# A change to a kernel

A Trainium2 kernel in Tile for eight cores. Each change is traced through the code before it is run; then its result is given, and at the end why.

## The inputs

From the reference program:

~~~python
D_MODEL = 1024
BATCH = 1
SEQ = 1024
DEPTH = 1
DEC_BATCH = 1
DEC_SEQ = 1024
PAST_LEN = 128
HEAD_DIM = 64
A_GROUPS = ((128, 1), (512, 4), (2048, 16))
A_HEADS_PER_GROUP = 4
A_HEADS = A_HEADS_PER_GROUP * len(A_GROUPS)
A_WIDTH = A_HEADS * HEAD_DIM
A_OUT = A_HEADS_PER_GROUP * HEAD_DIM
A_QBLOCK = 64
B_HEADS = 8
B_WIDTH = B_HEADS * HEAD_DIM
GRID_W = 64
NA_ROWS = 8
NA_COLS = 16
NA_QROWS = 8
NA_QCOLS = 16
ROPE_THETA = 500000.0
ROPE_DIMS = HEAD_DIM // 4
D_FF = 4 * D_MODEL
IN_COLS = 3 * A_WIDTH + 3 * B_WIDTH + 2 * D_MODEL
LN_EPS = 1e-5
DEEPNORM_ALPHA = (2.0 * DEPTH) ** 0.25
DEEPNORM_BETA = (8.0 * DEPTH) ** -0.25
NEG_INF = -1e30
kernel_name = "hybrid_dilated_neighbourhood_encoder"
_drawn_inputs = setup_float32
def setup_float32(seed: int = 0) -> dict:
    key = jax.random.key(0)
    ks = jax.random.split(key, 16)
    def nrm(k, shape, scale):
        return jax.random.normal(k, shape, jnp.float32) * scale
    return {
        'x_prompt': nrm(ks[0], (BATCH, SEQ, D_MODEL), 1.0),
        'x_sample': nrm(ks[1], (DEC_BATCH, DEC_SEQ, D_MODEL), 1.0),
        'w_in': nrm(ks[2], (DEPTH, D_MODEL, IN_COLS), D_MODEL ** -0.5),
        'b_gate': nrm(ks[3], (DEPTH, 2, D_MODEL), 0.1),
        'w_branch_a': nrm(ks[4], (DEPTH, A_OUT, D_MODEL), A_OUT ** -0.5),
        'w_branch_b': nrm(ks[5], (DEPTH, B_WIDTH, D_MODEL), B_WIDTH ** -0.5),
        'w_out': nrm(ks[6], (DEPTH, D_MODEL, D_MODEL), DEEPNORM_BETA * D_MODEL ** -0.5),
        'rel_pos_bias': nrm(ks[7], (DEPTH, B_HEADS, 2 * NA_ROWS - 1, 2 * NA_COLS - 1), 0.1),
        'ln1_g': 1.0 + nrm(ks[8], (DEPTH, D_MODEL), 0.02),
        'ln1_b': nrm(ks[9], (DEPTH, D_MODEL), 0.02),
        'w_ff1': nrm(ks[10], (DEPTH, D_MODEL, D_FF), D_MODEL ** -0.5),
        'b_ff1': nrm(ks[11], (DEPTH, D_FF), 0.02),
        'w_ff2': nrm(ks[12], (DEPTH, D_FF, D_MODEL), DEEPNORM_BETA * D_FF ** -0.5),
        'b_ff2': nrm(ks[13], (DEPTH, D_MODEL), 0.02),
        'ln2_g': 1.0 + nrm(ks[14], (DEPTH, D_MODEL), 0.02),
        'ln2_b': nrm(ks[15], (DEPTH, D_MODEL), 0.02),
    }
def setup_float32(seed=0):
    import zlib
    import numpy as np
    out = dict(_drawn_inputs(seed))
    spreads = {}
    factors = {'b_gate': 25.655,
     'rel_pos_bias': 8.0,
     'ln1_g': 7.681,
     'ln1_b': 7.326,
     'b_ff1': 19.572,
     'b_ff2': 120.487,
     'ln2_g': 24.19,
     'ln2_b': 23.892}
    for name, (base, spread) in spreads.items():
        noise = np.random.default_rng([zlib.crc32(name.encode()), seed]).standard_normal(out[name].shape)
        drawn = base * np.exp(spread * noise) if base else spread * noise
        out[name] = jnp.asarray(drawn.astype(out[name].dtype))
    for name, factor in factors.items():
        out[name] = (out[name] * factor).astype(out[name].dtype)
    return out
def setup_inputs():
    return {k: jnp.asarray(v).astype(jnp.bfloat16) for k, v in setup_float32(0).items()}
~~~

## The kernel

This version passes the check below.

~~~python
import numpy as np
import concourse.bass as bass
from concourse import mybir
from concourse.kernels.custom_comms.operand import get_peer_info
from concourse.libnrt import PhysicalAddress, logical_to_physical_core_id
BF = mybir.dt.bfloat16
F32 = mybir.dt.float32
ACT = mybir.ActivationFunctionType
ALU = mybir.AluOpType
NEG = -1e30
ALPHA = 2.0 ** 0.25
EPS = 1e-5
RG = [list(range(8))]
PW = 48
FA = 102
def input_shard_spec():
    return {}
def _np_bf16(a):
    import ml_dtypes
    return np.ascontiguousarray(np.asarray(a, dtype=np.float32).astype(ml_dtypes.bfloat16))
CCOLS = [(0, 23), (8, 31), (24, 31), (40, 24)]
CLO = [8, 0, 0, 0]
def _consts():
    half = 8
    inv = 500000.0 ** (-np.arange(half, dtype=np.float64) / half)
    ang = np.arange(1024, dtype=np.float64)[None, :] * inv[:, None]
    C = np.concatenate([np.cos(ang), np.cos(ang)], 0)
    S = np.concatenate([-np.sin(ang), np.sin(ang)], 0)
    rope = np.concatenate([C, S], 1)
    ident = np.eye(128)
    p = np.arange(128)[:, None]
    kk = np.arange(256)[None, :]
    m0 = np.where(np.abs(kk - 64 - p) <= 64, 0, NEG)
    m1a = np.where(np.abs(kk - p) <= 64, 0, NEG)
    m1b = np.where(np.abs(kk - 128 - p) <= 64, 0, NEG)
    k1 = np.arange(128)[None, :]
    m2 = np.where((k1 % 2) == (p % 2), 0, NEG)
    small = np.concatenate([ident, m0, m1a, m1b, m2, ident[::-1]], 1)
    mb = []
    for Rr in range(2):
        for Cc in range(4):
            r = 8 * Rr + p // 16
            c = 16 * Cc + p % 16
            c0, n = CCOLS[Cc]
            kr = (4 * Rr + np.arange(12))[None, :, None]
            kc = (c0 + np.arange(n))[None, None, :]
            wr = np.clip(r - 4, 0, 8)[:, :, None]
            wc = np.clip(c - 8, 0, 48)[:, :, None]
            ok = (kr >= wr) & (kr < wr + 8) & (kc >= wc) & (kc < wc + 16)
            mb.append(np.where(ok, 0, NEG).reshape(128, -1))
    maskb = np.concatenate(mb, 1)
    return _np_bf16(rope), _np_bf16(small), _np_bf16(maskb)
def kernel(tc, ins, outs):
    nc = tc.nc
    rope_c, small_c, maskb_c = _consts()
    rope_d = nc.inline_tensor(rope_c, name="rope_c")
    small_d = nc.inline_tensor(small_c, name="small_c")
    maskb_d = nc.inline_tensor(maskb_c, name="maskb_c")
    TB = maskb_c.shape[1]
    win = ins["w_in"][0].rearrange("(k p) f -> p k f", p=128)
    stgA = nc.dram_tensor("stgA", [1024, FA], F32)
    stgB = nc.dram_tensor("stgB", [1024, 128], BF)
    vbd = nc.dram_tensor("vbd", [1024, 192], BF)
    rpbd = nc.dram_tensor("rpbd", [2, 24 * PW], BF)
    from contextlib import ExitStack
    es = ExitStack()
    with es:
        P = es.enter_context(tc.tile_pool(name="persist", bufs=1))
        PS = es.enter_context(tc.tile_pool(name="ps", bufs=1, space=bass.MemoryType.PSUM))
        def ps_mm(shape, dt=F32):
            return PS.tile(shape, dt, tag="mm", name="mm", bufs=3)
        def ps_s(shape, dt=F32):
            return PS.tile(shape, dt, tag="s", name="s", bufs=2)
        def ps_t(shape, dt=BF):
            return PS.tile(shape, dt, tag="t", name="t", bufs=3)
        def ps_v(shape, dt=F32):
            return PS.tile(shape, dt, tag="t", name="t", bufs=3)
        small = P.tile([128, 1152], BF, name="small")
        xown = P.tile([128, 2, 1024], BF, name="xown")
        vecs = P.tile([128, 64], F32, name="vecs")
        hb = P.tile([128, 16], F32, name="hb")
        halfc = P.tile([128, 1], F32, name="halfc")
        nc.gpsimd.memset(halfc[:], -0.5)
        x1T = P.tile([128, 8, 256], BF, name="x1T")
        ident = small[:, 0:128]
        m0 = small[:, 128:384]
        m1 = [small[:, 384:640], small[:, 640:896]]
        m2 = small[:, 896:1024]
        J = small[:, 1024:1152]
        M = es.enter_context(tc.tile_pool(name="mid", bufs=1))
        KB = 1024
        wout = M.tile([128, 8, 1024], BF, name="wout", offset=0)
        mergedT = M.tile([128, 8, 256], BF, name="mergedT", offset=16 * KB)
        wbr = M.tile([128, 6, 1024], BF, name="wbr", offset=20 * KB)
        attnT = M.tile([128, 6, 256], BF, name="attnT", offset=32 * KB)
        sg = M.tile([128, 8, 512], BF, name="sg", offset=35 * KB)
        E = ExitStack()
        EP = E.enter_context(tc.tile_pool(name="early", bufs=1))
        WX = E.enter_context(tc.tile_pool(name="wgx", bufs=1))
        E1 = ExitStack()
        EA = E1.enter_context(tc.tile_pool(name="early1", bufs=1, side="right"))
        xT = EA.tile([128, 8, 1024], BF, name="xT")
        wqkv = EA.tile([128, 8, 960], BF, name="wqkv")
        rope = EA.tile([128, 2048], BF, name="rope")
        maskb = EA.tile([128, TB], BF, name="maskb")
        Eb = EA.tile([128, 2, 16 * PW], BF, name="Eb")
        Er = EA.tile([128, 2, 16 * PW], BF, name="Er")
        rp = EA.tile([2, 24, PW], BF, name="rp")
        vBn = EA.tile([128, 8, 192], BF, name="vBn")
        xoT = EP.tile([128, 8, 256], BF, name="xoT")
        Tb = EP.tile([128, 2, TB], BF, name="Tb")
        vecr = EP.tile([64, 128], BF, name="vecr")
        q01 = EP.tile([128, 1024], BF, name="q01")
        kz = [EP.tile([128, 1024], BF, tag=f"u{g}", name=f"kz{g}", bufs=1) for g in range(2)]
        q2 = EP.tile([128, 1024], BF, name="q2")
        k2 = EP.tile([128, 1024], BF, name="k2")
        qB = EP.tile([128, 1024], BF, name="qB")
        kBz = [EP.tile([128, 1024], BF, name=f"kBz{h}") for h in range(2)]
        nc.gpsimd.memset(kz[0][64:128, :], 0.0)
        nc.gpsimd.memset(kz[1][0:64, :], 0.0)
        nc.gpsimd.memset(q2[64:128, :], 0.0)
        nc.gpsimd.memset(k2[64:128, :], 0.0)
        nc.gpsimd.memset(kBz[0][64:128, :], 0.0)
        nc.gpsimd.memset(kBz[1][0:64, :], 0.0)
        vg0 = EP.tile([128, 9, 64], BF, name="vg0")
        vg1 = EP.tile([128, 8, 64], BF, name="vg1")
        vg2 = EP.tile([128, 8, 64], BF, name="vg2")
        vB = [EP.tile([128, 128], BF, name=f"vB{i}") for i in range(16)]
        oA = [EP.tile([128, 8, 34], F32, name=f"oA{g}") for g in range(3)]
        oB = EP.tile([128, 8, 128], BF, name="oB")
        got = {}
        def et(shape, dt, tag, bufs=2):
            return EP.tile(shape, dt, tag=tag, name=tag, bufs=bufs)
        es.enter_context(tc.manual_schedule(engines={mybir.EngineType.SP, mybir.EngineType.PE, mybir.EngineType.DVE, mybir.EngineType.Activation}))
        warm = EP.tile([128, 512], BF, name="warm")
        nc.vector.memset(warm[:], 0.0)
        pws = [ps_s([128, 512]) for _ in range(2)]
        for n in range(13):
            nc.tensor.matmul(pws[n > 6][:], warm[:, 0:128], warm[:], start=True, stop=True)
        woken = EP.tile([128, 1], F32, name="woken")
        nc.vector.memset(rp[:], 0.0)
        nc.vector.memset(rope[:, 0:1024], 1.0)
        nc.vector.memset(rope[:, 1024:2048], 0.0)
        pid = nc.partition_id()
        j = pid % 4
        nc.gpsimd.dma_start(rp[:, 4:19, 8:39], ins["rel_pos_bias"][0, bass.ds(j * 2, 2), :, :])
        nc.gpsimd.dma_start(rpbd[:, :], rp[:].rearrange("h a b -> h (a b)"))
        def ldx(*bounds):
            with tc.If(pid < 4) as br:
                for lo, hi in zip(bounds, bounds[1:]):
                    nc.sync.dma_start_transpose(out=xT[:, :, lo:hi], in_=ins["x_prompt"][0, lo:hi, :])
            with br.Else():
                for lo, hi in zip(bounds, bounds[1:]):
                    nc.sync.dma_start_transpose(out=xT[:, :, lo:hi], in_=ins["x_sample"][0, lo:hi, :])
        def ldq(a, off, n, step, w, eng=nc.sync):
            for i in range(n):
                eng.dma_start(wqkv[:, :, a + i * w:a + (i + 1) * w], win[:, :, bass.ds(j * w + off + i * step, w)])
        if True:
            ldq(0, 0, 2, 256, 64)
            nc.scalar.copy(woken[:], pws[0][:, 0:1])
            ldq(128, 768, 2, 256, 64, nc.scalar)
            ldx(0, 256)
            ldx(256, 384, 512)
            ldq(256, 512, 2, 768, 64)
            ldq(768, 2048, 1, 256, 64)
            ldq(832, 3328, 1, 512, 128)
            for p0 in (0, 64):
                nc.sync.dma_start(rope[p0:p0 + 16, :], rope_d[:, :])
            ldx(512, 768, 1024)
            ldq(640, 1536, 1, 256, 64)
            nc.sync.dma_start(small[:], small_d[:, :])
            ldq(704, 1792, 1, 256, 64)
            ldq(384, 2304, 2, 512, 128)
            for s, nm in enumerate(("x_prompt", "x_sample")):
                nc.sync.dma_start_transpose(out=xoT[:, :, s * 128:(s + 1) * 128], in_=ins[nm][0, bass.ds(pid * 128, 128), :])
            nc.sync.dma_start(vecr[0:16, :], ins["b_gate"][0].rearrange("g (k p) -> (g k) p", p=128))
            nc.sync.dma_start(vecr[16:24, :], ins["ln1_g"][0].rearrange("(k p) -> k p", p=128))
            nc.sync.dma_start(vecr[24:32, :], ins["ln1_b"][0].rearrange("(k p) -> k p", p=128))
            nc.sync.dma_start(vecr[32:64, :], ins["b_ff1"][0].rearrange("(k p) -> k p", p=128))
            nc.sync.dma_start(maskb[:], maskb_d[:, :])
            for h in range(2):
                src = bass.AP(rpbd, h * 24 * PW, [[PW, 8], [1, 16], [1, 16 * PW]])
                nc.sync.dma_start(Er[:, h, :], src)
            wg = [WX.tile([128, 2048], BF, name=f"wg{k}", offset=k * 4 * KB) for k in range(8)]
            def ldg(*ks):
                for k in ks:
                    nc.sync.dma_start(wg[k][:], win[:, k, 3840:5888])
            ldg(0)
        def proj1(hf, jobs, parts=((0, 512),)):
            pss = [ps_mm([128, 512]) for _ in jobs]
            for c, (lo, w) in enumerate(parts):
                for ps, (a, evac) in zip(pss, jobs):
                    for k in range(8):
                        nc.tensor.matmul(ps[:, lo:lo + w], wqkv[:, k, a:a + 128], xT[:, k, hf * 512 + lo:hf * 512 + lo + w],
                                         start=(k == 0), stop=(k == 7))
                        if k == 4:
                            flush()
                    if c == len(parts) - 1:
                        evac(ps, hf)
        pend = []
        spq = []
        filling = []
        exchanged = []
        def flush():
            while pend:
                pend.pop(0)[1]()
        SWAP = list(range(8, 16)) + list(range(8)) + list(range(16, 32))
        def rope_evac(dsts):
            def f(ps, hf):
                sl = slice(hf * 512, (hf + 1) * 512)
                raw = EA.tile([128, 512], BF, tag="raw", name="raw", bufs=2)
                nc.scalar.copy(raw[:], ps[:])
                rot = EA.tile([128, 512], BF, tag="t2", name="t2", bufs=1)
                t1 = EA.tile([128, 512], BF, tag="t1", name="t1", bufs=2)
                def both():
                    nc.vector.tensor_mul(rot[:], rot[:], rope[:, 1024 + hf * 512:1024 + (hf + 1) * 512])
                def put(p0, n, dst, d0):
                    nc.vector.tensor_add(dst[d0:d0 + n, sl], t1[p0:p0 + n, :], rot[p0:p0 + n, :])
                e1 = nc.vector if filling else nc.gpsimd
                work = [lambda: nc.vector.stream_shuffle(rot[:], raw[:], SWAP),
                        lambda: e1.tensor_mul(t1[:], raw[:], rope[:, hf * 512:(hf + 1) * 512]), both]
                work += [lambda d=d: put(*d) for d in dsts]
                for i, w in enumerate(work):
                    pend.append([-2 * i, w])
            return f
        def kB_evac(ps, hf):
            hs = slice(hf * 512, (hf + 1) * 512)
            nc.scalar.copy(kBz[0][0:64, hs], ps[0:64, :])
            nc.scalar.copy(kBz[1][64:128, hs], ps[64:128, :])
        ev01 = [(0, rope_evac([(0, 128, q01, 0)])), (128, rope_evac([(0, 64, kz[0], 0), (64, 64, kz[1], 64)])),
                (256, rope_evac([(0, 64, q2, 0), (64, 64, k2, 0)]))]
        def vB_part(groups):
            for t2 in groups:
                psv = ps_mm([128, 2, 192])
                for t in range(2):
                    for k in range(8):
                        nc.tensor.matmul(psv[:, t, :], xT[:, k, (t2 * 2 + t) * 128:(t2 * 2 + t + 1) * 128],
                                         wqkv[:, k, 768:960], start=(k == 0), stop=(k == 7))
                        if k % 4 == 3:
                            yield 400
                (nc.vector.tensor_copy if filling else nc.scalar.copy)(vBn[:, t2 * 2:t2 * 2 + 2, :], psv[:])
        proj1(0, ev01[0:2], ((0, 256), (256, 128), (384, 128)))
        proj1(0, ev01[2:3])
        for n, _ in enumerate(vB_part((0, 1))):
            if n == 2:
                flush()
        proj1(1, ev01[0:1], ((0, 256), (256, 256)))
        proj1(1, ev01[1:2])
        def vchunk(ps_ap, lhs, a, n):
            for k in range(8):
                nc.tensor.matmul(ps_ap, lhs(k), wqkv[:, k, a:a + n], start=(k == 0), stop=(k == 7))
        psv = ps_mm([128, 8, 64])
        for i in range(1, 8):
            o = 64 + 128 * (i - 1)
            vchunk(psv[:, i, :], lambda k: xT[:, k, o:o + 128], 640, 64)
            if i == 4:
                flush()
        nc.scalar.copy(vg0[:, 1:8, :], psv[:, 1:8, :])
        psv = ps_mm([64, 2, 64])
        for i, o in ((0, 0), (1, 960)):
            vchunk(psv[:, i, :], lambda k: xT[:, k, o:o + 64], 640, 64)
        nc.scalar.copy(vg0[0:64, 0:9:8, :], psv[:])
        filling.append(True)
        def f_v(dst, view, a):
            psv = ps_mm([128, 8, 64])
            for i in range(8):
                for k in range(8):
                    nc.tensor.matmul(psv[:, i, :], view(i, k), wqkv[:, k, a:a + 64], start=(k == 0), stop=(k == 7))
                    if k % 4 == 3:
                        yield 140
            nc.vector.tensor_copy(dst[:], psv[:])
        def f_proj(a, evac, side=None, hfs=(0, 1)):
            for hf in hfs:
                ps = ps_mm([128, 512])
                for k in range(8):
                    nc.tensor.matmul(ps[:], wqkv[:, k, a:a + 128], xT[:, k, hf * 512:(hf + 1) * 512],
                                     start=(k == 0), stop=(k == 7))
                    yield 263
                    if side is not None and k % 4 == 3:
                        next(side, None)
                        yield 200
                evac(ps, hf)
        def q_evac(ps, hf):
            for Cc in range(4):
                nc.scalar.copy(qB[:, (hf * 4 + Cc) * 128:(hf * 4 + Cc + 1) * 128].rearrange("p (r c) -> p r c", c=16),
                               ps[:].rearrange("p (r c) -> p r c", c=64)[:, :, 16 * Cc:16 * Cc + 16])
        def f_vB():
            yield from vB_part((2, 3))
            nc.sync.dma_start(vbd[:, :].rearrange("(t p) f -> p t f", p=128), vBn[:])
            spq.append(lambda: ldg(1))
            spq.append(lambda: nc.sync.dma_start(vg2[:], vbd[:, 0:64].rearrange("(m r) f -> m r f", r=8)))
            spq.extend(lambda k=k: ldg(k) for k in (2, 3))
            def gather(eng, a, Cc):
                c0, n = CCOLS[Cc]
                eng.dma_start(vB[a * 4 + Cc][0:4 * n, :],
                              vbd[:, :].rearrange("(r c) f -> r c f", c=64)[4 * a:4 * a + 4, c0:c0 + n, 64:192])
            for a in range(4):
                for Cc in (0, 2):
                    gather(nc.gpsimd, a, Cc)
            spq.append(lambda: [gather(nc.sync, 0, Cc) for Cc in (1, 3)])
            for a in range(4):
                spq.append(lambda a=a: ldg(4 + a))
            for a in range(1, 4):
                spq.append(lambda a=a: [gather(nc.sync, a, Cc) for Cc in (1, 3)])
            spq.append(lambda: nc.sync.dma_start(wbr[:, 0:2, :], ins["w_branch_a"][0].rearrange("(k p) f -> p k f", p=128)))
            spq.append(lambda: nc.sync.dma_start(wbr[:, 2:6, :], ins["w_branch_b"][0].rearrange("(k p) f -> p k f", p=128)))
            for s, nm in enumerate(("x_prompt", "x_sample")):
                spq.append(lambda s=s, nm=nm: nc.sync.dma_start(xown[:, s, :], ins[nm][0, bass.ds(pid * 128, 128), :]))
        offs = {}
        off = 0
        for Rr in range(2):
            for Cc in range(4):
                offs[(Rr, Cc)] = off
                off += 12 * CCOLS[Cc][1]
        def f_bias():
            for h in range(2):
                for q in range(2):
                    ps = ps_mm([128, 8 * PW])
                    nc.tensor.matmul(ps[:], J, Er[:, h, q * 8 * PW:(q + 1) * 8 * PW], start=True, stop=True)
                    nc.scalar.mul(Eb[:, h, q * 8 * PW:(q + 1) * 8 * PW], ps[:], 8.0)
                    yield
            for Rr in range(2):
                for Cc in range(4):
                    c0, n = CCOLS[Cc]
                    off = offs[(Rr, Cc)]
                    for h in range(2):
                        ev = Eb[:, h, :].rearrange("p (a b) -> p a b", b=PW)
                        ev = ev[:, 4 - 4 * Rr:16 - 4 * Rr, CLO[Cc]:CLO[Cc] + n]
                        nc.gpsimd.tensor_add(Tb[:, h, off:off + 12 * n].rearrange("p (a b) -> p a b", b=n), ev,
                                             maskb[:, off:off + 12 * n].rearrange("p (a b) -> p a b", b=n))
        tg = [EP.tile([128, 8, 64], BF, name=f"tg{g}") for g in range(3)]
        def combine():
            rA = got["A"]
            st = rA[:].bitcast(BF).rearrange("p r (g f) -> p r g f", f=68)
            stf = rA[:].rearrange("p r (g f) -> p r g f", f=34)
            cf = EP.tile([128, 8, 3], F32, name="cf")
            mm_ = EP.tile([128, 8], F32, name="mmx")
            nc.vector.tensor_copy(cf[:], stf[:, :, :, 32])
            nc.vector.tensor_reduce(mm_[:], cf[:], mybir.AxisListType.X, ALU.min)
            nc.vector.tensor_sub(cf[:], mm_[:].unsqueeze(2).to_broadcast([128, 8, 3]), cf[:])
            nc.scalar.activation(cf[:], cf[:], ACT.Exp)
            dn = EP.tile([128, 8, 3], F32, name="dn")
            nc.vector.tensor_mul(dn[:], cf[:], stf[:, :, :, 33])
            ds_ = EP.tile([128, 8], F32, name="ds_")
            nc.vector.tensor_reduce(ds_[:], dn[:], mybir.AxisListType.X, ALU.add)
            nc.vector.reciprocal(ds_[:], ds_[:])
            nc.vector.tensor_mul(cf[:], cf[:], ds_[:].unsqueeze(2).to_broadcast([128, 8, 3]))
            for g in range(3):
                nc.vector.tensor_mul(tg[g][:], st[:, :, g, 0:64], cf[:, :, g].unsqueeze(2).to_broadcast([128, 8, 64]))
            nc.vector.tensor_add(tg[0][:], tg[0][:], tg[1][:])
            nc.vector.tensor_add(tg[0][:], tg[0][:], tg[2][:])
        def transposes_A():
            for s in range(2):
                pt = ps_s([128, 2, 128], BF)
                for k in range(2):
                    nc.tensor.transpose(pt[:, k, :], tg[0][:, 4 * s + 2 * k:4 * s + 2 * k + 2, :].rearrange("p a b -> p (a b)"), ident)
                nc.scalar.mul(attnT[:, 0:2, s * 128:(s + 1) * 128], pt[:], 0.5)
        def transposes_B():
            rB = got["B"]
            for s in range(2):
                pt = ps_t([128, 4, 128], BF)
                for k in range(4):
                    got["trB"] = nc.tensor.transpose(pt[:, k, :], rB[:, 4 * s + k, :], ident).ins.name
                nc.vector.tensor_scalar(attnT[:, 2:6, s * 128:(s + 1) * 128], pt[:], 0.5, None, ALU.mult)
        def f_xo():
            pvv = ps_t([128, 64], BF)
            nc.tensor.transpose(pvv[:], vecr[:], ident[0:64, 0:64])
            nc.vector.tensor_copy(vecs[:], pvv[:])
            nc.vector.tensor_scalar(hb[:], vecs[:, 0:16], 0.5, None, ALU.mult)
            yield 70
        def f_gates():
            for f in range(8):
                if f == 7:
                    transposes_A()
                ps = ps_mm([128, 512])
                for g in range(2):
                    if f == 7 and g == 1:
                        assert exchanged
                        transposes_B()
                    for k in range(8):
                        nc.tensor.matmul(ps[:, g * 256:(g + 1) * 256], wg[k][:, g * 1024 + f * 128:g * 1024 + (f + 1) * 128],
                                         xoT[:, k, :], start=(k == 0), stop=(k == 7))
                        if k % 2 == 1:
                            yield 270
                def tanh(f=f, ps=ps):
                    for g in range(2):
                        nc.scalar.activation(sg[:, f, g * 256:(g + 1) * 256], ps[:, g * 256:(g + 1) * 256], ACT.Tanh,
                                             bias=hb[:, g * 8 + f:g * 8 + f + 1], scale=0.5)
                pend.append([1, tanh])
                if f == 4:
                    combine()
        bias = f_bias()
        fillers = [
            ("vB", f_vB()),
            ("vg1", f_v(vg1, lambda i, k: xT[:, k, :].rearrange("p (s r) -> p r s", r=4)[:, i // 2, 128 * (i % 2):128 * (i % 2) + 128], 704)),
            ("qk2", f_proj(256, ev01[2][1], None, (1,))),
            ("xo", f_xo()),
            ("qB", f_proj(384, q_evac, bias)),
            ("kB", f_proj(512, kB_evac, bias)),
            ("gates", f_gates()),
        ]
        done = set()
        seen = set()
        credit = [0.0]
        def step():
            name, gen = fillers[0]
            try:
                c = next(gen)
                for p in pend:
                    p[0] += 1
                for p in [p for p in pend if p[0] > 3]:
                    pend.remove(p)
                    p[1]()
                return c
            except StopIteration:
                done.add(name)
                fillers.pop(0)
                return 0
        def fill(ns):
            credit[0] += ns
            while fillers and credit[0] > 0:
                credit[0] -= step()
        def require(*names):
            if all(n in seen for n in names):
                return
            seen.update(names)
            while not all(n in done for n in names):
                step()
            flush()
        turn = [0]
        def block(q, k, mask, nk, chunks, fin, den, byd=False):
            c = {}
            def s1():
                turn[0] += den is None
                ps = (ps_mm if den is None and turn[0] % 3 == 0 else ps_s)([128, nk])
                nc.tensor.matmul(ps[:], q(), k(), start=True, stop=True)
                st = ps
                negm = et([128, 1], F32, "negm", 4)[:, 0:1] if den is None else den[0]
                nc.vector.tensor_tensor_reduce(out=st[:, 0:nk], in0=ps[:], in1=mask, scale=-0.125, scalar=3e38,
                                               op0=ALU.add, op1=ALU.min, accum_out=negm)
                pb = EA.tile([128, 256], BF, tag="pbA", name="pbA", bufs=5) if byd else et([128, 384], BF, "pb", 3)
                d = et([128, 1], F32, "den", 4)[:, 0:1] if den is None else den[1]
                nc.scalar.activation(pb[:, 0:nk], st[:, 0:nk], ACT.Exp, scale=-1.0, bias=negm, accum_out=d)
                c["pb"], c["d"] = pb, d
            def s2():
                pb = c["pb"]
                if byd:
                    c["ptb"] = EA.tile([128, 2, 128], BF, tag="ptbA", name="ptbA", bufs=5)
                    nc.sync.dma_start_transpose(out=c["ptb"][:], in_=pb[:])
                    return
                pt = ps_t([128, 3, 128], BF)
                ptb = et([128, 3, 128], BF, "ptb", 3)
                cpy = nc.vector.tensor_copy
                o = 0
                for ci, (n, v) in enumerate(chunks):
                    nc.tensor.transpose(pt[0:n, ci, :], pb[:, o:o + n], ident)
                    o += n
                if all(ch[0] == chunks[0][0] for ch in chunks):
                    n = chunks[0][0]
                    cpy(ptb[0:n, 0:len(chunks), :], pt[0:n, 0:len(chunks), :])
                else:
                    for ci, (n, v) in enumerate(chunks):
                        cpy(ptb[0:n, ci, :], pt[0:n, ci, :])
                c["ptb"] = ptb
            def s3():
                pv = ps_v([128, 64])
                for ci, (n, v) in enumerate(chunks):
                    nc.tensor.matmul(pv[:], c["ptb"][0:n, ci, :], v, start=(ci == 0), stop=(ci == len(chunks) - 1))
                fin(pv, c["d"])
            return s1, s2, s3, byd
        left = [8, 8, 8]
        def finA(g, i):
            def f(pv, d):
                nc.scalar.copy(oA[g][:, i, 0:32].bitcast(BF), pv[:])
                left[g] -= 1
                if left[g] == 0:
                    if g == 0:
                        nc.gpsimd.dma_start(stAv[0].rearrange("(b p) f -> p b f", p=128), oA[0][:])
                    elif g == 1:
                        for h in range(2):
                            nc.sync.dma_start(stAv[1][512 * h:512 * h + 512, :].rearrange("(p r) f -> p r f", r=4),
                                                oA[1][:].rearrange("p (r h) f -> p h r f", h=2)[:, h])
                    else:
                        nc.sync.dma_start(stAv[2].rearrange("(p i) f -> p i f", i=8), oA[2][:])
                        exchange_A()
            return f
        def exchange_A():
            rA = got["A"] = EP.tile([128, 8, FA], F32, tag="u0", name="rA", bufs=1)
            with tc.collective(replica_groups=RG, shared_outs=[rA[:]], sems=1) as cc:
                (recv,) = cc.sems
                inc = cc.remote_dma_broadcast_einops(rA[:], stgA[:, :], remote_sem=recv, rearrange="R (S p) f -> S p R f")
                cc.wait_inc(recv, inc, acquire=[rA[:]])
        def stA(g, i):
            return (oA[g][:, i, 32:33], oA[g][:, i, 33:34])
        def finB(i, h):
            def f(pv, d):
                rc = et([128, 1], F32, "rc", 4)
                nc.vector.reciprocal(rc[:], d)
                nc.scalar.mul(oB[:, i, 64 * h:64 * h + 64], pv[:], rc[:, 0:1])
                if h == 1:
                    Rr, Cc = i // 4, i % 4
                    dst = stgB[:, :].rearrange("(r c) f -> r c f", c=64)[8 * Rr:8 * Rr + 8, 16 * Cc:16 * Cc + 16, :]
                    nc.sync.dma_start(dst, oB[:, i, :])
            return f
        stAv = [stgA[:, g * 34:(g + 1) * 34] for g in range(3)]
        q1v = q01[:].rearrange("p (s r) -> p r s", r=4)
        k1v = kz[1][:].rearrange("p (s r) -> p r s", r=4)
        q2v = q2[:].rearrange("p (m r) -> p r m", r=8)
        k2v = k2[:].rearrange("p (m r) -> p r m", r=8)
        qBv = qB[:].rearrange("p (b q) -> p b q", q=128)
        kBv = [kBz[h][:].rearrange("p (r c) -> p r c", c=64) for h in range(2)]
        jobs = []
        for i in range(8):
            lo, hi = max(0, 128 * i - 64), min(1024, 128 * i + 192)
            ch = [(64 if c in (0, 8) else 128, vg0[0:64 if c in (0, 8) else 128, c, :]) for c in (i, i + 1)]
            mo = lo - (128 * i - 64)
            jobs.append(((), block(lambda i=i: q01[:, 128 * i:128 * i + 128], lambda lo=lo, hi=hi: kz[0][:, lo:hi],
                                   m0[:, mo:mo + hi - lo], hi - lo, ch, finA(0, i), stA(0, i), i in (1, 2, 3, 4, 5)), 670))
        for i in range(8):
            r, h = i // 2, i % 2
            jobs.append((("vg1",) if i < 7 else ("vg1", "qk2"), block(lambda r=r, h=h: q1v[:, r, 128 * h:128 * h + 128], lambda r=r: k1v[:, r, :], m1[h], 256,
                                         [(128, vg1[:, 2 * r, :]), (128, vg1[:, 2 * r + 1, :])], finA(1, i), stA(1, i)), 670))
        for i in range(8):
            jobs.append((("vB", "qk2"), block(lambda i=i: q2v[:, i, :], lambda i=i: k2v[:, i, :], m2, 128,
                                               [(128, vg2[:, i, :])], finA(2, i), stA(2, i)), 670))
        for Rr in range(2):
            for Cc in range(4):
                c0, n = CCOLS[Cc]
                i = Rr * 4 + Cc
                for h in range(2):
                    o = offs[(Rr, Cc)]
                    ch = [(4 * n, vB[(Rr + a) * 4 + Cc][0:4 * n, 64 * h:64 * h + 64]) for a in range(3)]
                    jobs.append((("vB", "qB", "kB", "xo"),
                                 block(lambda h=h, i=i: qBv[:, i, :],
                                       lambda h=h, Rr=Rr, c0=c0, n=n: kBv[h][:, 4 * Rr:4 * Rr + 12, c0:c0 + n],
                                       Tb[:, h, o:o + 12 * n], 12 * n, ch, finB(i, h), None), 430))
        def ldf(k, h, eng):
            return eng.dma_start(wff1[k][:, h * 2048:(h + 1) * 2048], ins["w_ff1"][0, k * 128:(k + 1) * 128, h * 2048:(h + 1) * 2048])
        e1_open = True
        N = len(jobs)
        late = {}
        for i, jb in enumerate(jobs):
            late.setdefault(i + (7 if jb[1][3] else 3), []).append(jb[1][2])
        for i in range(N + 3):
            w = jobs[min(i, N - 1)][2]
            if i < N:
                require(*jobs[i][0])
                if i == 24:
                    while len(spq) > 4:
                        spq.pop(0)()
                if i >= 24 and e1_open:
                    e1_open = False
                    for _ in range(4):
                        step()
                    E1.close()
                    F1C = ExitStack()
                    F1 = F1C.enter_context(tc.tile_pool(name="ff1", bufs=1, side="right", reuse_waits="tile"))
                    wff1 = [F1.tile([128, 4096], BF, name=f"wff1_{k}") for k in range(8)]
                if i in (31, 34):
                    h = slice(0, 4) if i == 31 else slice(4, 8)
                    nc.scalar.dma_start(wout[:, h, :], ins["w_out"][0].rearrange("(k p) f -> p k f", p=128)[:, h, :])
                jobs[i][1][0]()
                if jobs[i][1][3]:
                    jobs[i][1][1]()
                for _ in range(min(len(spq), 2 if i > 5 else 0)):
                    spq.pop(0)()
            fill(w / 2)
            if 0 <= i - 2 < N and not jobs[i - 2][1][3]:
                jobs[i - 2][1][1]()
            fill(w / 2)
            for s3 in late.get(i, ()):
                s3()
        rB = got["B"] = EP.tile([128, 8, 128], BF, tag="u1", name="rB", bufs=1)
        with tc.collective(replica_groups=RG, shared_outs=[rB[:]], sems=1) as cc:
            (recv,) = cc.sems
            inc = cc.remote_dma_broadcast_einops(rB[:], stgB[:, :], remote_sem=recv, rearrange="R (S p) f -> S p R f")
            cc.wait_inc(recv, inc, acquire=[rB[:]])
        exchanged.append(True)
        require("gates")
        flush()
        for h in range(2):
            for k in range(8):
                d = ldf(k, h, nc.sync)
                if h == 0 and k == 0:
                    tc.add_manual_dep(d.ins, got["trB"], mybir.DependencyInfo(mybir.DependencyClass.Sync, mybir.DependencyReason.DATA),
                                      reason="the exchange goes first")
        tms = [P.tile([128, 256], BF, name=f"tm{i}") for i in range(2)]
        tms += [M.tile([128, 256], BF, name=f"tm{2 + i}", offset=43 * KB + 512 * i) for i in range(2)]
        def branch(s, f):
            ps = (ps_mm if f % 2 else ps_s)([128, 256])
            fs = slice(f * 128, (f + 1) * 128)
            ts = slice(s * 128, (s + 1) * 128)
            for k in range(2):
                nc.tensor.matmul(ps[:, 0:128], wbr[:, k, fs], attnT[:, k, ts], start=(k == 0), stop=(k == 1))
            for k in range(2, 6):
                nc.tensor.matmul(ps[:, 128:256], wbr[:, k, fs], attnT[:, k, ts], start=(k == 2), stop=(k == 5))
            tm = tms[(8 * s + f) % 4]
            nc.vector.scalar_tensor_tensor(tm[:].rearrange("p (g t) -> p g t", g=2), sg[:, f, :].rearrange("p (g s t) -> p s g t", g=2, s=2)[:, s],
                                           1.0, ps[:].rearrange("p (g t) -> p g t", g=2), ALU.add, ALU.mult)
            nc.gpsimd.tensor_add(mergedT[:, f, ts], tm[:, 0:128], tm[:, 128:256])
        for f in range(8):
            branch(0, f)
        for f in range(4):
            branch(1, f)
        E.close()
        L = es.enter_context(tc.tile_pool(name="late", bufs=1, reuse_waits="tile"))
        wff2 = [L.tile([128, 4, 1024], BF, name=f"wff2_{k}") for k in range(8)]
        gb = L.tile([128, 5, 1024], BF, name="gb")
        z = [L.tile([128, 1024], F32, name=f"z{s}") for s in range(2)]
        xh = [L.tile([128, 1024], BF, name=f"xh{s}") for s in range(2)]
        def lt(shape, dt, tag, bufs=2):
            return L.tile(shape, dt, tag=tag, name=tag, bufs=bufs)
        for q in range(8):
            nc.sync.dma_start(wff2[q][:], ins["w_ff2"][0, q * 512:(q + 1) * 512, :].rearrange("(k p) f -> p k f", p=128))
        for i, nm in enumerate(["ln1_g", "ln1_b", "b_ff2", "ln2_g", "ln2_b"]):
            nc.sync.dma_start(gb[:, i, :], ins[nm][0:1, :].to_broadcast([128, 1024]))
        def ln_stats(stt):
            mv = lt([128, 2], F32, "mv")
            nc.vector.bn_aggr(mv[:], stt[:].rearrange("p a b -> p (a b)"))
            rs = lt([128, 1], F32, "rs")
            nc.vector.tensor_scalar(rs[:], mv[:, 1:2], EPS, None, ALU.add)
            nc.gpsimd.tensor_tensor(rs[:], rs[:], halfc[:], ALU.pow)
            return mv, rs
        stts = [lt([128, 3, 6], F32, f"stt{s}", 1) for s in range(2)]
        lnv = {}
        def wo(s, h, mid=None):
            for i, c0, n in ([(0, 0, 512)], [(1, 512, 256), (2, 768, 256)])[h]:
                ps = ps_mm([128, n])
                hs = slice(c0, c0 + n)
                for k in range(8):
                    nc.tensor.matmul(ps[:], mergedT[:, k, s * 128:(s + 1) * 128], wout[:, k, hs], start=(k == 0), stop=(k == 7))
                if i == 1 and mid is not None:
                    mid()
                nc.vector.scalar_tensor_tensor(z[s][:, hs], xown[:, s, hs], ALPHA, ps[:], ALU.mult, ALU.add)
                if s == 0:
                    nc.vector.bn_stats(stts[s][:, i, :], z[s][:, hs])
                elif i == 2:
                    for i, c0, n in ((0, 0, 512), (1, 512, 256), (2, 768, 256)):
                        nc.vector.bn_stats(stts[s][:, i, :], z[s][:, c0:c0 + n])
            if h == 1:
                lnv[s] = ln_stats(stts[s])
        def norm(s):
            mv, rs = lnv[s]
            if s == 1:
                nc.vector.tensor_scalar(xh[s][:], z[s][:], mv[:, 0:1], rs[:, 0:1], ALU.subtract, ALU.mult)
                return
            nm = lt([128, 1], F32, "nm")
            nc.vector.scalar_tensor_tensor(nm[:], mv[:, 0:1], -1.0, rs[:], ALU.mult, ALU.mult)
            nc.vector.tensor_scalar(xh[s][:, 0:512], z[s][:, 0:512], mv[:, 0:1], rs[:, 0:1], ALU.subtract, ALU.mult)
            nc.scalar.activation(xh[s][:, 512:1024], z[s][:, 512:1024], ACT.Identity, bias=nm[:, 0:1], scale=rs[:, 0:1])
        def x1t(s):
            onA = (2, 5, 7) if s == 0 else (3, 6)
            lst = [[k for k in range(8) if k not in onA], list(onA)]
            pts = [ps_t([128, len(q), 128], BF) for q in lst]
            loc = {k: pts[i][:, q.index(k), :] for i, q in enumerate(lst) for k in q}
            for k in range(8):
                nc.tensor.transpose(loc[k], xh[s][:, k * 128:(k + 1) * 128], ident)
            for k in range(8):
                if k in onA:
                    nc.scalar.activation(x1T[:, k, s * 128:(s + 1) * 128], loc[k], ACT.Identity, bias=vecs[:, 24 + k:25 + k], scale=vecs[:, 16 + k:17 + k])
                else:
                    nc.vector.tensor_scalar(x1T[:, k, s * 128:(s + 1) * 128], loc[k], vecs[:, 16 + k:17 + k], vecs[:, 24 + k:25 + k], ALU.mult, ALU.add)
        def ff1(f, t0, n):
            ps = ps_mm([128, n])
            for k in range(8):
                nc.tensor.matmul(ps[:], wff1[k][:, f * 128:(f + 1) * 128], x1T[:, k, t0:t0 + n], start=(k == 0), stop=(k == 7))
            rl = lt([128, 256], BF, "rl", 3)
            nc.scalar.activation(rl[:, 0:n], ps[:], ACT.Relu, bias=vecs[:, 32 + f:33 + f])
            (nc.gpsimd if n == 128 and t0 == 0 else nc.vector).tensor_mul(hidT[:, f, t0:t0 + n], rl[:, 0:n], rl[:, 0:n])
        wo(0, 0)
        for f in range(4, 8):
            branch(1, f)
        wo(0, 1)
        norm(0)
        wo(1, 0)
        wo(1, 1, lambda: x1t(0))
        hidT = M.tile([128, 32, 256], BF, name="hidT", offset=20 * KB)
        xr = [M.tile([128, 1024], F32, name=f"xr{s}", offset=(36 + 4 * s) * KB) for s in range(2)]
        NF = 12
        norm(1)
        for f in range(NF):
            if f == NF - 4:
                x1t(1)
            ff1(f, 0, 128)
        for f in range(NF):
            ff1(f, 128, 128)
        for f in range(NF, 32):
            ff1(f, 0, 256)
        nc.vector.scalar_tensor_tensor(gb[:, 1, :], gb[:, 1, :], ALPHA, gb[:, 2, :], ALU.mult, ALU.add)
        nc.gpsimd.tensor_mul(xr[0][:], xh[0][:], gb[:, 0, :])
        nc.vector.scalar_tensor_tensor(xr[0][:], xr[0][:], ALPHA, gb[:, 1, :], ALU.mult, ALU.add)
        F1C.close()
        GP = es.enter_context(tc.tile_pool(name="gat", bufs=1, side="right", reuse_waits="tile"))
        gat = [GP.tile([128, 8, 1024], BF, name=f"gat{s}") for s in range(2)]
        gbs = {1: gb, 2: M.tile([128, 5, 512], BF, name="gbh", offset=0), 4: M.tile([128, 5, 256], BF, name="gbq", offset=5 * KB)}
        xq = M.tile([128, 1024], BF, name="xq", offset=8 * KB)
        stq = [M.tile([128, 6, 6], F32, name=f"stq{i}", offset=10 * KB + 512 * i) for i in range(2)]
        stc = [M.tile([128, 2, 6], F32, name=f"stc{i}", offset=11 * KB + 128 * i) for i in range(2)]
        stx = [M.tile([128, 2, 4, 6], F32, name=f"stx{i}", offset=12 * KB + 512 * i) for i in range(2)]
        blk = M.tile([128, 4, 6], F32, name="blk", offset=13 * KB)
        G = M.tile([128, 128], F32, name="G", offset=14 * KB)
        epsc = M.tile([128, 1], F32, name="epsc", offset=13 * KB + 512)
        nc.gpsimd.memset(epsc[:], EPS)
        nc.gpsimd.memset(blk[:], 0.0)
        for q in range(4):
            nc.gpsimd.memset(blk[32 * q:32 * q + 32, q, :], 1.0)
        nc.gpsimd.tensor_add(G[:, 0:64], ident[:, 0:64], ident[:, 64:128])
        nc.gpsimd.tensor_add(G[:, 96:128], G[:, 0:32], G[:, 32:64])
        for q in range(3):
            nc.gpsimd.tensor_copy(G[:, 32 * q:32 * q + 32], G[:, 96:128])
        xrd = M.tile([128, 256], BF, name="xrd", offset=15 * KB + 512)
        GROUPS = [(0, 32, 4, 0), (32, 32, 4, 256), (64, 64, 2, 512)]
        for nq in (2, 4):
            T, W = 128 // nq, 1024 // nq
            for q in range(nq):
                nc.vector.tensor_copy(gbs[nq][T * q:T * q + T, :, :], gb[T * q:T * q + T, :, W * q:W * q + W])
        for t0, T, nq, o in GROUPS:
            W = 1024 // nq
            for q in range(nq):
                nc.sync.dma_start(xq[T * q:T * q + T, o:o + W], xh[1][t0:t0 + T, W * q:W * q + W])
        for t0, T, nq, o in GROUPS:
            cs = slice(o, o + 1024 // nq)
            nc.gpsimd.tensor_mul(xr[1][:, cs], xq[:, cs], gbs[nq][:, 0, :])
            nc.vector.scalar_tensor_tensor(xrd[:] if t0 == 32 else xr[1][:, cs], xr[1][:, cs], ALPHA, gbs[nq][:, 1, :], ALU.mult, ALU.add)
        with tc.collective(replica_groups=RG, shared_outs=[gat[0][:], gat[1][:]], sems=5) as cc:
            def send(i, pieces, acq):
                recv = cc.sems[i]
                for arm in tc.SwitchCoreId([mybir.EngineType.Pool], n=128):
                    rank = arm.logical % 8
                    base = arm.logical - rank
                    phys = [PhysicalAddress.from_phys(logical_to_physical_core_id(base + r, 0)) for r in range(8)]
                    peer = [get_peer_info(phys[r], phys[0]) for r in range(8)]
                    if rank == 0:
                        if i == 0:
                            cc.wait_entry_barrier(synchronizes=[])
                        cc.wait_inc(recv, sum(bin(peer[r].peer_dma_mask).count("1") for r in range(1, 8)), acquire=[acq])
                    else:
                        me = peer[rank]
                        cc.remote_dma_fused([bass.RemoteDMATransfer(dma_engine_mask=me.peer_dma_mask, pieces=[
                            ([bass.Src(src)], [bass.Dst(dst[:, rank, :], rid=me.peer_routing_id, pnc=me.peer_pid, write_sem=recv.sem)])
                            for src, dst in pieces])])
            def stats2(mv):
                sd = lt([128, 1], F32, "sd")
                nc.scalar.activation(sd[:], mv[:, 1:2], ACT.Sqrt, bias=epsc[:, 0:1])
                return sd
            def out_ln(s, mv, zs, cols, gq, src=None):
                sd = stats2(mv)
                rs = lt([128, 1], F32, "rs")
                for j, (a, n) in enumerate(cols):
                    hs = slice(zs + a, zs + a + n)
                    nc.vector.scalar_tensor_tensor(z[s][:, hs], z[s][:, hs] if src is None else src, mv[:, 0:1], gq[:, 3, a:a + n], ALU.subtract, ALU.mult)
                    if j == 0:
                        nc.vector.reciprocal(rs[:], sd[:])
                    nc.vector.scalar_tensor_tensor(xh[s][:, hs], z[s][:, hs], rs[:, 0:1], gq[:, 4, a:a + n], ALU.mult, ALU.add)
            for c0, n in ((0, 512), (512, 384), (896, 128)):
                ps = ps_mm([128, n])
                for f in range(32):
                    nc.tensor.matmul(ps[:], hidT[:, f, 0:128], wff2[f // 4][:, f % 4, c0:c0 + n], start=(f == 0), stop=(f == 31))
                nc.vector.tensor_add(z[0][:, c0:c0 + n], ps[:], xr[0][:, c0:c0 + n])
                w = 256 if c0 == 0 else 128
                for q in range(n // w):
                    nc.vector.bn_stats(stq[0][:, (q if c0 == 0 else c0 // 128 - 2 + q), :], z[0][:, c0 + q * w:c0 + (q + 1) * w])
            mv = lt([128, 2], F32, "mv")
            nc.vector.bn_aggr(mv[:], stq[0][:].rearrange("p a b -> p (a b)"))
            out_ln(0, mv, 0, [(0, 512), (512, 512)], gb)
            for h in range(2):
                hs = slice(512 * h, 512 * h + 512)
                send(h, [(xh[0][:, hs], gat[0][:, :, hs])], gat[0][:, :, hs])
                nc.scalar.dma_start(outs[0][0, 0:128, hs], xh[0][:, hs], cond=pid < 1)
                nc.sync.dma_start(outs[0][0, 128:1024, hs].rearrange("(r p) f -> p r f", p=128), gat[0][:, 1:8, hs], cond=pid < 1)
            def ff2(t0, T, nq, o, c0, n, mid=None, at=20):
                W = 1024 // nq
                ps = ps_mm([128, n])
                if t0 == 32:
                    for q in range(nq):
                        nc.tensor.matmul(ps[T * q:T * q + T, :], ident[:, T * q:T * q + T], xrd[:], start=True, stop=False)
                for f in range(32):
                    if f == at and mid is not None:
                        mid()
                    for q in range(nq):
                        nc.tensor.matmul(ps[T * q:T * q + T, :], hidT[:, f, 128 + t0:128 + t0 + T],
                                         wff2[f // 4][:, f % 4, W * q + c0:W * q + c0 + n], start=(f == 0 and t0 != 32), stop=(f == 31))
                if t0 == 32:
                    return ps[:]
                zs = slice(o + c0, o + c0 + n)
                nc.vector.tensor_add(z[1][:, zs], ps[:], xr[1][:, zs])
                return z[1][:, zs]
            def finish(t0, T, nq, o, mv, src=None):
                W = 1024 // nq
                out_ln(1, mv, o, [(0, W)], gbs[nq], src)
                send({0: 2, 64: 3, 32: 4}[t0], [(xh[1][T * q:T * q + T, o:o + W], gat[1][t0:t0 + T, :, W * q:W * q + W]) for q in range(nq)], gat[1][t0:t0 + T, :, :])
                for q in range(nq):
                    eng = nc.sync if q % 2 == 0 else nc.scalar
                    eng.dma_start(outs[1][0, t0:t0 + T, W * q:W * q + W], xh[1][T * q:T * q + T, o:o + W], cond=pid < 1)
                nc.sync.dma_start(outs[1][0, 128:1024, :].rearrange("(r p) f -> p r f", p=128)[t0:t0 + T], gat[1][t0:t0 + T, 1:8, :], cond=pid < 1)
            def share(j, i, pst):
                nc.tensor.matmul(pst[:, 24 * i:24 * i + 24], G[:], stx[j][:, i, :, :].rearrange("p a b -> p (a b)"), start=True, stop=True)
            def quarter(j, mid=None):
                zz = ff2(*GROUPS[j], 0, 256, mid)
                nc.vector.bn_stats(stc[j][:, 0, :], zz)
                nc.vector.tensor_mul(stx[j][:, 0, :, :], blk[:], stc[j][:, 0:1, :].to_broadcast([128, 4, 6]))
                return zz
            def close(j, src):
                pst = ps_v([128, 24])
                share(j, 0, pst)
                mv = lt([128, 2], F32, "mv")
                nc.vector.bn_aggr(mv[:], pst[:])
                finish(*GROUPS[j], mv, src)
            quarter(0)
            st = stq[1]
            for i, (c0, n) in enumerate(((0, 384), (384, 128))):
                zz = ff2(*GROUPS[2], c0, n, (lambda: close(0, None)) if i == 0 else None)
                nc.vector.bn_stats(st[:, i, :], zz)
                for h in range(2):
                    nc.vector.tensor_copy(st[64 * h:64 * h + 64, 2 + i, :], st[64 - 64 * h:128 - 64 * h, i, :])
            mv = lt([128, 2], F32, "mv")
            nc.vector.bn_aggr(mv[:], st[:, 0:4, :].rearrange("p a b -> p (a b)"))
            finish(*GROUPS[2], mv)
            close(1, quarter(1))
~~~

## The check

Each version is built for the chip and then run in the instruction-level simulator with its race detector on. The run must end, and the outputs must be finite and agree with the reference within bounds. A version can fail by a data race, a semaphore race, a deadlock, NaN or inf, wrong values, a read of memory that it has not written, or a refusal by the build. The simulator fills memory that was never written with NaN and refuses most reads of bytes that still belong to an earlier tile. Tile gives a tile its slot at its first write; tiles of one tag take their slots in the order in which the code first writes them, while other ready work may be reordered; a deadlock over slots is found when the kernel is built.

## Change 1, to the kernel above

~~~diff
--- before.py
+++ after.py
@@ -438,14 +438,14 @@
                 negm = et([128, 1], F32, "negm", 4)[:, 0:1] if den is None else den[0]
                 nc.vector.tensor_tensor_reduce(out=st[:, 0:nk], in0=ps[:], in1=mask, scale=-0.125, scalar=3e38,
                                                op0=ALU.add, op1=ALU.min, accum_out=negm)
-                pb = EA.tile([128, 256], BF, tag="pbA", name="pbA", bufs=5) if byd else et([128, 384], BF, "pb", 3)
+                pb = EA.tile([128, 256], BF, tag="pbA", name="pbA", bufs=6) if byd else et([128, 384], BF, "pb", 3)
                 d = et([128, 1], F32, "den", 4)[:, 0:1] if den is None else den[1]
                 nc.scalar.activation(pb[:, 0:nk], st[:, 0:nk], ACT.Exp, scale=-1.0, bias=negm, accum_out=d)
                 c["pb"], c["d"] = pb, d
             def s2():
                 pb = c["pb"]
                 if byd:
-                    c["ptb"] = EA.tile([128, 2, 128], BF, tag="ptbA", name="ptbA", bufs=5)
+                    c["ptb"] = EA.tile([128, 2, 128], BF, tag="ptbA", name="ptbA", bufs=6)
                     nc.sync.dma_start_transpose(out=c["ptb"][:], in_=pb[:])
                     return
                 pt = ps_t([128, 3, 128], BF)
@@ -515,7 +515,7 @@
             ch = [(64 if c in (0, 8) else 128, vg0[0:64 if c in (0, 8) else 128, c, :]) for c in (i, i + 1)]
             mo = lo - (128 * i - 64)
             jobs.append(((), block(lambda i=i: q01[:, 128 * i:128 * i + 128], lambda lo=lo, hi=hi: kz[0][:, lo:hi],
-                                   m0[:, mo:mo + hi - lo], hi - lo, ch, finA(0, i), stA(0, i), i in (1, 2, 3, 4, 5)), 670))
+                                   m0[:, mo:mo + hi - lo], hi - lo, ch, finA(0, i), stA(0, i), i in (0, 1, 2, 3, 4, 5)), 670))
         for i in range(8):
             r, h = i // 2, i % 2
             jobs.append((("vg1",) if i < 7 else ("vg1", "qk2"), block(lambda r=r, h=h: q1v[:, r, 128 * h:128 * h + 128], lambda r=r: k1v[:, r, :], m1[h], 256,
~~~

### Trace

1. The diff, hunk by hunk.
 - Tag `pbA` ([128,256] BF, pool `EA`) goes from 5 to 6 slots, 512 bytes per partition each.
 - Tag `ptbA` ([128,2,128] BF, pool `EA`) goes from 5 to 6 slots, also 512 bytes each.
 - Group-0 job `i=0` gets `byd` true, so its probabilities leave the PE transpose (`ps_t`, tags `pb`/`ptb`) for `dma_start_transpose`, and its `s3` moves in `late` from trip 3 to trip 7.

2. Space. Do two more slots of 512 bytes fit?
 - `persist`: 2304+4096+256+64+32+4096+1024 = 11872.
 - `mid`: ends at 44 KiB = 45056.
 - `early`: 4096 (`xoT`) + 10464 (`Tb`, TB = 2·12·109 = 2616) + 256 + 2048 + 3264 (`u0`, sized by `rA`) + 2048 (`u1`) + 6144 + 4096 + 3200 + 4096 + 3264 + 2048 + 3072 + 256 + 1056 + 4992 for the small `et` tags = 54400.
 - `wgx`: 32768.
 - `early1`: 16384+15360+4096+5248+3072+3072+2304+3072+5120+3072+3072 = 63872.
 - The total is 207968 bytes. The Trainium skill's SBUF page gives about 208 KiB usable, which is 212992, so roughly 4.9 KiB stay free. No refusal on space follows.

3. Slots and order. Jobs 0 to 5 now take six `pbA` and six `ptbA` tiles, with six slots each, so none waits for a release. In the loop, `s1` and `s2` of a `byd` job run in the same trip, for `i` = 0..5. Their `s3` run at trips 7 to 12, while jobs 6 and 7 finish at trips 9 and 10. `left[0]` counts eight `finA` calls in any order and reaches 0 at trip 12, from job 5, as before. No slot cycle appears, and the semaphores for these accesses are Tile's.

4. Shapes of job 0. `lo, hi = max(0, 128 * i - 64), min(1024, 128 * i + 192)` gives lo = 0 and hi = 192, so nk = 192. Then `mo = lo - (128 * i - 64)` is 64, and the mask is `m0[:, 64:256]`, 192 columns wide. The list `ch` holds c = 0 with n = 64 over `vg0[0:64, 0, :]`, and c = 1 with n = 128 over `vg0[0:128, 1, :]`. The middle job 3 has lo = 320, hi = 576, nk = 256 and chunks of 128 and 128. Job 5 has lo = 576, hi = 832, again 256. Job 0 is the only `byd` job whose nk is below 256.

5. Which bytes of `pb` does job 0 write? The sole writer is `nc.scalar.activation(pb[:, 0:nk], st[:, 0:nk], ACT.Exp, ...)`, covering columns 0..191. The tile is `EA.tile([128, 256], BF, tag="pbA", ...)`, the first of its tag, with no memset and no earlier tenant of that slot. Columns 192..255 are never written.

6. Which bytes are read? `nc.sync.dma_start_transpose(out=c["ptb"][:], in_=pb[:])` reads all 256 columns of all 128 partitions. Columns 192..255, 64 columns or 128 bytes per partition, are read unwritten. Tile's dependency waits order the DMA after the `Exp`, but the `Exp` does not cover those bytes. For jobs 1 to 5 nk is 256 and the same read is covered in full.

7. Would the unwritten part remain unused afterwards? Column block 0..127 lands in `ptb[:, 0, :]` and block 128..255 in `ptb[:, 1, :]`. `s3` uses `c["ptb"][0:n, ci, :]`: for ci = 0 it takes rows 0..63, keys 0..63, which match `vg0` chunk 0. For ci = 1 it takes rows 0..127 of block 1, columns 128..255. Rows 64..127 there are the unwritten columns, NaN in the simulator, and they feed a matmul that spreads them over `pv` and `oA[0][:, 0, :]`.

8. Is the layout right apart from the filling? No. Chunk 1 must pair with keys 64..191, since `vg0[:, 1, :]` holds tokens from o = 64. The old PE path kept the offset `o` (0, then 64) through `pb[:, o:o + n]`. The DMA path splits at 128, so keys 64..127 are dropped and keys 128..191 meet the V rows of 64..127. Finite data in the tail would still give wrong values.

9. Operand legality. The transpose is on the SP queue with a 2-byte dtype, 128 partitions, and an SBUF destination, the same shape as for jobs 1 to 5. The extra transpose shares the SP stream with the others, and the DMA page's warning concerns two different streams. Nothing is refused here.

10. Weighing. Three effects share one cause: the unwritten read at the DMA, the NaN in the job 0 matmul, and the misaligned V rows. The read comes first and occurs on every schedule, so the forecast is a failure on a read of never-written memory, with NaN as its consequence.

Verdict before the run: it reads memory that it has not written, or goes out of bounds (chance of passing: 2 in 100).

### Result

The version read memory that it had not written, or went out of bounds.

~~~text
concourse.bass_interp.WorkerFailure: Worker process crashed during simulation: 1 (exit code 1), 2 (exit code 1), 3 (exit code 1), 4 (exit code 1), 5 (exit code 1), 6 (exit code 1), 7 (exit code 1), 8 (exit code 1)
Worker 1 raised RuntimeError: Attempt to read data for sbuf tensor pbA_497 (id: 87) accessed memory that's partially uninitialized
(The other workers' errors are in this exception's `raised`, and on stderr.)
~~~

## Trying a fix

Steps 5 and 6 found it: `pbA_497` is plausibly job 0's tile, whose columns 192..255 `in_=pb[:]` reads unwritten on workers 1 to 8. Step 8's layout slip needs the same cure: blocks must start at columns 0 and 64, so transposing `pb[:, 0:128]` and `pb[:, 64:192]` mends both.

~~~diff
--- before.py
+++ after.py
@@ -447,5 +447,10 @@
                 if byd:
                     c["ptb"] = EA.tile([128, 2, 128], BF, tag="ptbA", name="ptbA", bufs=6)
-                    nc.sync.dma_start_transpose(out=c["ptb"][:], in_=pb[:])
+                    if nk == 256:
+                        nc.sync.dma_start_transpose(out=c["ptb"][:], in_=pb[:])
+                    else:
+                        for ci in range(2):
+                            o = ci * chunks[0][0]
+                            nc.sync.dma_start_transpose(out=c["ptb"][:, ci:ci + 1, :], in_=pb[:, o:o + 128])
                     return
                 pt = ps_t([128, 3, 128], BF)
~~~

Both reads stay inside the 192 written columns. Block 0 rows 0..63 hold keys 0..63 and block 1 holds keys 64..191, matching `vg0`; rows 64..127 of block 0 are finite and unused. Both transposes are on SP, 64 columns is 128 bytes and so 32-byte aligned, and space does not change. The remaining risk is a refusal of an output whose middle dimension is 1, a form the kernel has not used, so a pass is likely. Chance of passing: 88 in 100.

The patched version passed the check.

The pass confirms that both DMA outputs with middle dimension 1 build and that job 0's values agree; the patched version was not run on a chip. The patch cures the fault and keeps all six jobs on the DMA path, at the price of a second transpose for job 0. The cause says "reads unwritten on workers 1 to 8": the message prints the read for worker 1 alone, and exit codes for all eight.

## Why change 1 failed

The check's rule decides it: a `dma_start_transpose` source must cover only written bytes. Before the change, every job sent to the DMA path had `nk` 256, and job 0 stayed on the PE path, which cuts `pb[:, o:o + n]` by chunk. A chip would compute wrong values for job 0: the second block pairs keys 128 to 191 with V rows of tokens 64 to 127. On a chip this is not run.

The trace in hindsight. Steps 5 and 6 decided it. Step 7 is too wide in one place: `finA` copies `pv` only into columns 0 to 31 of `oA[0][:, 0, :]`, while columns 32 and 33 hold the row statistics, which the unwritten columns do not enter; the NaN itself was never reached. The recount of step 2 gives 207968 bytes, about 4,900 below the usable space of about 212,800, and the pass of the patched version, with the same six slots per tag, shows that the build accepts it. Step 8's split at 64 against the fixed split at 128 was masked by the earlier stop; the patched version mends it by starting the second read at column 64, but no run tested it alone. Job 7 has chunks of 128 and 64: sent down the patched branch, its second read would cover columns 128 to 255, of which 192 to 255 are unwritten. It stays on the PE path.

To carry over. When an edge block is moved onto a path that reads a whole fixed-size tile, compare the block's written length and chunk boundaries with that tile: here 192 columns with a split at 64, against 256 with a split at 128.
